# A change to a kernel

A Trainium2 kernel in Tile. Each change is traced through the code before it is run; then its result is given, and at the end why.

## The inputs

From the reference program:

~~~python
D_MODEL = 1024
BATCH = 1
SEQ = 512
DEPTH = 1
CHUNK = 64
POOL_WIDTH = 1024
POOL_WINDOWS = (2, 4, 8, 16)
POOL_GROUPS = len(POOL_WINDOWS)
POOL_GROUP_WIDTH = POOL_WIDTH // POOL_GROUPS
HGRN_WIDTH = 1024
HGRN_EXPAND = 128
HGRN_HEADS = HGRN_WIDTH // HGRN_EXPAND
HGRN_HEAD_V = HGRN_WIDTH // HGRN_HEADS
MIX_WIDTH = POOL_WIDTH + HGRN_WIDTH
IN_WIDTH = 2 * POOL_WIDTH + 4 * HGRN_WIDTH
EPS = 1e-6
GRID_W = 64
CTX_LEN = 256
D_MIX = D_MODEL
C_CONV = D_MIX // 2
CONV_K = 31
N_HEADS = 8
QK_NOPE = 64
QK_ROPE = 32
V_DIM = 64
Q_LORA = 384
KV_LORA = 256
D_FF = 2816
FFN_K = 3
Q_BLOCK = 128
ROPE_THETA = 10000.0
LN_EPS = 1e-5
ALPHA = (2 * DEPTH) ** 0.25
BETA = (8 * DEPTH) ** -0.25
D_IN = 2 * C_CONV + Q_LORA + KV_LORA + QK_ROPE
SOFTMAX_SCALE = (QK_NOPE + QK_ROPE) ** -0.5
_drawn_inputs = setup_inputs
def setup_inputs(seed=0):
    out = dict(first_inputs(seed))
    for name, value in second_inputs(seed + 1).items():
        if name != "x":
            out[name + "_2"] = value
    return out
def setup_inputs(seed=0):
    import zlib
    import numpy as np
    out = dict(_drawn_inputs(seed))
    spreads = {}
    factors = {'ada_b': 4.357,
     'pool_scale': 5.366,
     'hgrn_norm_w': 4.186,
     'norm_post_w': 3.524,
     'ctx_2': 7.958,
     'b_ada_2': 3.485,
     'conv_dw_b_2': 8.0,
     'conv_ln_g_2': 7.4,
     'conv_ln_b_2': 40.026,
     'q_norm_g_2': 8.0,
     'kv_norm_g_2': 8.0,
     'b_o_2': 5.389,
     'ln1_b_2': 2.683,
     'ffn_dw_b_2': 8.0,
     'b_down_2': 5.698,
     'ln2_b_2': 2.823}
    for name, (base, spread) in spreads.items():
        noise = np.random.default_rng([zlib.crc32(name.encode()), seed]).standard_normal(out[name].shape)
        drawn = base * np.exp(spread * noise) if base else spread * noise
        out[name] = __import__('jax').numpy.asarray(drawn.astype(out[name].dtype))
    for name, factor in factors.items():
        out[name] = (out[name] * factor).astype(out[name].dtype)
    return out
~~~

## The kernel

This version passes the check below. Parts that the changes do not touch are left out, as marked.

~~~python
import concourse.bass as bass
import concourse.tile as tile
from concourse import mybir
F32 = mybir.dt.float32
F32R = mybir.dt.float32r
U8 = mybir.dt.uint8
AF = mybir.ActivationFunctionType
ALU = mybir.AluOpType
AX = mybir.AxisListType
PSUM = bass.MemoryType.PSUM
S = 512
D = 1024
P = 128
KD = D // P
NT = S // P
HEADS = 8
CTX = 256
NCT = CTX // P
NKT = NCT + NT
QL = 384
KVL = 256
DFF = 2816
NFF = DFF // P
CONVK = 31
PADC = 16
VPW = 15 + S + 15
POOLW = (2, 4, 8, 16)
PADP = 16
EPS = 1e-6
LN_EPS = 1e-5
ALPHA = float(2.0 ** 0.25)
SM_SCALE = float(96.0 ** -0.5)
LEVELS = (1, 2, 4, 8, 16, 32, 64)
COLS = {}
def _cols(name, n, _at=[0]):
    COLS[name] = (_at[0], n)
    _at[0] += n
    return _at[0]
for _n, _k in (("c", 8), ("c2", 8), ("cc", 8), ("npw", 8), ("ab", 24), ("lbp", 8), ("hnw", 1),
               ("psc", 8), ("b2", 48), ("cw", 4 * CONVK), ("cb", 4), ("clg", 4), ("clb", 4),
               ("qg", 3), ("kg", 2), ("l1g", 8), ("l1b", 8), ("fw", 3 * 2 * NFF), ("fb", 2 * NFF)):
    NCOL = _cols(_n, _k)
ROWS = ("ab_gate", "npost", "b2_g1", "b2_g2", "b_o", "l1g", "l1b", "b_down", "l2g", "l2b")
class Kern:
    def __init__(self, tc, a):
        self.tc, self.nc, self.a = tc, tc.nc, a
        self.items, self.emitted, self.subs, self.taken = [], 0, [], 0
        self.LA = 2
        self.bg, self.turn, self.width = [], 0, 1
        self.spent, self.period = 0.0, 1.3
        self.slots, self.unfinished, self.age = {}, [], 99
    def stage(self, ap):
        n = ap.shape[-1]
        p = self.stages[self.emitted % len(self.stages)]
        st = p.tile([P, 2048], F32, tag="st", bufs=2, name=f"st{self.emitted}")
        self.nc.sync.dma_start(st[:, :n], ap)
        return st
    def add_w(self, ap, sub, where="ring"):
        self.items.append(("w", ap, sub, where))
    def add_fn(self, *fns):
        self.items += [("fn", fn) for fn in fns]
    def emit_next(self):
# ... lines 63 to 68 left out
        _, ap, sub, where = it
# ... lines 70 to 72 left out
        pool, tag, bufs = self.slots[where]
        for j in range(ap.shape[-1] // sub):
            hi = pool.tile([P, 1024], F32R, tag=tag, bufs=bufs, name=f"wh{i}_{j}")
            lo = pool.tile([P, 1024], F32R, tag=tag, bufs=bufs, name=f"wl{i}_{j}")
            self.split(hi[:, :sub], lo[:, :sub], st[:, j * sub:(j + 1) * sub])
            self.subs.append((hi, lo))
    def ahead(self, n):
        while len(self.subs) < self.taken + n and self.emitted < len(self.items):
            self.emit_next()
    def fns(self):
        while self.emitted < len(self.items) and self.items[self.emitted][0] == "fn":
            self.emit_next()
        self.finish()
    def w(self, la=None):
        self.ahead(1 + (self.LA if la is None else la))
        r = self.subs[self.taken]
        self.subs[self.taken] = None
        self.taken += 1
        return r
    def tick(self):
        if self.bg:
            g = self.bg[self.turn % min(self.width, len(self.bg))]
            self.turn += 1
            if next(g, self) is self:
                self.bg.remove(g)
    def drain(self, n=0):
        while len(self.bg) > n:
            self.tick()
    def pass_time(self, t):
        self.spent += t
        while self.spent >= self.period:
            self.spent -= self.period
            self.tick()
    def mm3(self, out, L, R, first, last):
        mm = self.nc.tensor.matmul
        mm(out, L[0], R[0], start=first, stop=False)
        mm(out, L[0], R[1], start=False, stop=False)
        mm(out, L[1], R[0], start=False, stop=last)
        self.pass_time(out.shape[-1] * (0.65 / 512))
    def ps(self, name):
        return self.p_ps.tile([P, 512], F32, tag="ps", name=name)
    def pz(self, name):
        return self.p_ps.tile([P, 512], F32, tag="z", name=name)
    def small(self, tag, name, n=1):
        return self.p_small.tile([P, n], F32, tag=tag, name=name)
    def col(self, name, i=0, n=1):
        o = COLS[name][0] + i
        return self.cols[:, o:o + n]
    def row(self, t, name, tag=None, bufs=1):
        if tag is not None:
            t = t.tile([P, D], F32, tag=tag, bufs=bufs, name=f"row_{name}")
        i = ROWS.index(name)
        self.nc.sync.dma_start(t, self.a["rows"][i:i + 1, :].to_broadcast([P, D]))
        return t
    def split(self, hi, lo, src):
        self.nc.scalar.activation(hi, src, AF.Copy)
        self.nc.vector.tensor_tensor(lo, src, hi.bitcast(F32), ALU.subtract)
    def rstd(self, out, ssq, scale, eps, n=1):
        self.nc.vector.tensor_scalar(out, ssq, scale, eps, ALU.mult, ALU.add)
        self.nc.gpsimd.tensor_tensor(out, out, self.mhalf[:, :n], ALU.pow)
    def bn(self, name):
        return self.small("bn", f"bn_{name}", 12)
    def ln_scale(self, name, st, n):
        mv = self.small("mv", f"mv_{name}", 2)
        self.nc.vector.bn_aggr(mv, st[:, :6 * n])
        rs = self.small("rs", f"rs_{name}")
        self.rstd(rs, mv[:, 1:2], 1.0, LN_EPS)
        return mv[:, 0:1], rs
    def ln_apply(self, name, dst, src, mean, rs):
        nm = self.small("nm", f"nm_{name}")
        self.nc.vector.tensor_scalar(nm, mean, rs, -1.0, ALU.mult, ALU.mult)
        self.nc.scalar.activation(dst, src, AF.Identity, bias=nm, scale=rs)
    def ln_apply2(self, name, t, mean, rs):
        self.nc.vector.tensor_scalar(t[:, :512], t[:, :512], mean, rs, ALU.subtract, ALU.mult)
        self.ln_apply(name, t[:, 512:], t[:, 512:], mean, rs)
    def stats(self, st, i, src):
        self.nc.vector.bn_stats(st[:, 6 * i:6 * i + 6], src)
    def ada_sum(self, name, ap, cvec):
        nc = self.nc
        st = self.stage(ap).rearrange("p (k n) -> p k n", k=KD)
        acc = [self.p_small.tile([P, 256], F32, tag="acc", bufs=3, name=f"acc_{name}_{ci}") for ci in range(len(cvec))]
        for ci, cv in enumerate(cvec):
            nc.vector.tensor_scalar(acc[ci], st[:, 0, :], self.cs[:, cv:cv + 1], None, ALU.mult)
        for k in range(1, KD):
            for ci, cv in enumerate(cvec):
                nc.vector.scalar_tensor_tensor(acc[ci], st[:, k, :], self.cs[:, cv + k:cv + k + 1], acc[ci], ALU.mult, ALU.add)
        return acc
    def finish(self, keep=0, age=0):
        u = self.unfinished
        while u and (sum(x[0] for x in u) > keep or u[0][1] <= self.emitted - age):
            u.pop(0)[2]()
    def ada_cols(self, name, ap, cvec, use):
        n = len(cvec)
        def fn():
            self.finish(3 - n, 99)
            acc = self.ada_sum(name, ap, cvec)
            def end():
                pt = self.ps(f"pc_{name}")
                for ci in range(n):
                    for j in range(2):
                        self.nc.tensor.matmul(pt[:, j * n + ci:j * n + ci + 1], acc[ci][:, j * P:(j + 1) * P], self.ones[:, 0:1], start=True, stop=True)
                for ci in range(n):
                    use(ci, pt[:, ci:ci + 1], pt[:, n + ci:n + ci + 1])
            self.unfinished.append((n, self.emitted, end))
        return fn
    def ada_pair(self, name, ap, use):
        nc = self.nc
        state = {}
        def half(h):
            st = self.stage(ap[h]).rearrange("p (k n) -> p k n", k=4)
            if h == 0:
                state["acc"] = self.p_f.tile([P, 512], F32, tag="accp", bufs=2, name=f"acc_{name}")
            acc = state["acc"]
            for kk in range(4):
                k = 4 * h + kk
                if k == 0:
                    nc.vector.tensor_scalar(acc, st[:, kk, :], self.cs[:, k:k + 1], None, ALU.mult)
                else:
                    nc.vector.scalar_tensor_tensor(acc, st[:, kk, :], self.cs[:, k:k + 1], acc, ALU.mult, ALU.add)
        def end():
            pt = self.ps(f"pc_{name}")
            for j in range(4):
                nc.tensor.matmul(pt[:, j:j + 1], state["acc"][:, j * P:(j + 1) * P], self.ones[:, 0:1], start=True, stop=True)
            use(pt)
        return [lambda: half(0), lambda: half(1)], end
    def ada_row(self, name, ap, cv, use):
        def fn():
            self.finish(2, 99)
            acc, = self.ada_sum(name, ap, (cv,))
            def end():
                pt = self.ps(f"pb_{name}")
                self.nc.tensor.matmul(pt[:, :256], self.ones, acc, start=True, stop=True)
                use(pt[:, :256])
            self.unfinished.append((1, self.emitted, end))
        return fn
    def build(self):
        tc, nc, a = self.tc, self.nc, self.a
        from contextlib import ExitStack
        def pool(name, stack, space=None, bufs=1):
            kw = {} if space is None else {"space": space}
            return stack.enter_context(tc.tile_pool(name=name, bufs=bufs, reuse_waits="tile", **kw))
        with ExitStack() as es:
# ... lines 215 to 221 left out
            with ExitStack() as s1:
                self.p_ps = pool("psA", s1, PSUM, 4)
                with ExitStack() as s2:
                    self.p_mix = pool("mix", s2)
                    self.slots["mix"] = (self.p_mix, "mx", 14)
                    self.mix = [None] * 16
                    with ExitStack() as s3:
                        self.p_f = pool("p0", s3)
                        self.stages = [self.p_stage, self.p_f]
                        z6 = self.start()
                    self.stages = [self.p_stage]
                    with ExitStack() as s3:
                        self.p_f = pool("p1", s3)
                        self.mixer(z6)
                    self.p_f = pool("p1o", s2)
                    self.slots["hx"] = (self.p_f, "hx", 4)
                    cn = self.phase_wout()
                s3 = es.enter_context(ExitStack())
                self.p_2 = pool("p2", s3)
                with ExitStack() as s4:
                    self.p_f = pool("p2i", s4)
                    self.phase2_in(cn)
            with ExitStack() as s1:
                self.p_ps = pool("psB", s1, PSUM, 2)
                self.p_ps2 = pool("psB2", s1, PSUM, 3)
                with ExitStack() as s4:
                    self.p_f = pool("p2a", s4)
                    self.attention()
            s3.close()
            self.p_ps = pool("psC", es, PSUM, 4)
            with ExitStack() as s4:
                self.p_f = pool("p3", s4)
                self.slots["wx"] = (self.p_f, "wx", 8)
                up = self.phase_wo()
            self.p_f = pool("p4", es)
            self.phase_ffn(up)
    def constants(self):
        nc, a, pc = self.nc, self.a, self.p_const
        self.cols = pc.tile([P, NCOL], F32, name="cols")
        nc.sync.dma_start(self.cols, a["cols"])
        self.ident = pc.tile([P, P], F32, name="ident")
        nc.sync.dma_start(self.ident, a["ident"])
        self.ones = pc.tile([P, P], F32, name="ones")
        nc.vector.memset(self.ones, 1.0)
        self.mhalf = pc.tile([P, 4], F32, name="mhalf")
        nc.vector.memset(self.mhalf, -0.5)
        self.mask = pc.tile([P, len(LEVELS), 256], U8, name="mask")
        self.rc = pc.tile([P, 4, 16], F32, name="rc")
        self.cosn = pc.tile([P, NT, 16], F32, name="cosn")
        self.sinn = pc.tile([P, NT, 16], F32, name="sinn")
        self.krs = pc.tile([P, NKT, 32], F32, name="krs")
        self.H = self.p_H.tile([P, KD, 2, S], F32R, name="H")
        self.g1 = self.p_H.tile([P, D], F32, name="g1")
        self.g2 = self.p_H.tile([P, D], F32, name="g2")
        self.scr = [[nc.dram_tensor(f"scr{i}_{m}", [P, D], F32, kind="Internal").ap() for m in range(NT)] for i in range(2)]
    def late_constants(self):
        nc, a = self.nc, self.a
        st = self.p_stage.tile([P, 2048], F32, tag="st", bufs=2, name="maskf")
        nc.sync.dma_start(st[:, :448], a["mask"])
        nc.gpsimd.tensor_copy(self.mask.rearrange("p l (c t) -> p l c t", c=NT),
                              st[:, :448].rearrange("p (l t) -> p l t", t=64)[:, :, None, :].to_broadcast([P, len(LEVELS), NT, 64]))
        nc.sync.dma_start(self.rc, a["rc"])
        nc.sync.dma_start(self.cosn, a["cosn"])
        nc.sync.dma_start(self.sinn, a["sinn"])
    def schedule(self):
        nc, a, pc = self.nc, self.a, self.p_const
        A = self.A = pc.tile([P, 8], F32, name="A")
        B = self.B = pc.tile([P, 8], F32, name="B")
        self.A1 = pc.tile([P, 2, 16], F32, name="A1")
        self.A3 = pc.tile([P, 16], F32, name="A3")
        b1 = pc.tile([P, 8], F32, name="b1")
        b21 = pc.tile([P, 16], F32, name="b21")
# ... lines 294 to 297 left out
        def use_ada1(j):
            def use(pt):
                for i in range(2):
                    k = 2 * j + i
                    nc.scalar.activation(A[:, k:k + 1], pt[:, 2 * i:2 * i + 1], AF.Identity, bias=b1[:, k:k + 1], scale=self.col("npw", k))
                    nc.scalar.activation(B[:, k:k + 1], pt[:, 2 * i + 1:2 * i + 2], AF.Identity, bias=self.col("ab", k))
            return use
        def use_sc1(k):
            def use(ci, sc, sh):
                ts(self.A1[:, ci, k:k + 1], sc, b21[:, k:k + 1], None, ALU.add)
                ts(self.A1[:, ci, 8 + k:9 + k], sh, self.col("b2", k), None, ALU.add)
            return use
        def use_sc2(k):
            def use(ci, sc, sh):
                t = self.small("t2", f"t2_{k}", 2)
                ts(t[:, 0:1], sc, b21[:, 8 + k:9 + k], None, ALU.add)
                ts(t[:, 1:2], sh, self.col("b2", 24 + k), None, ALU.add)
                nc.vector.tensor_tensor(self.A3[:, k:k + 1], t[:, 0:1], self.col("l1g", k), ALU.mult)
                nc.vector.scalar_tensor_tensor(self.A3[:, 8 + k:9 + k], t[:, 0:1], self.col("l1b", k), t[:, 1:2], ALU.mult, ALU.add)
            return use
        def use_gate(j):
            def use(pt):
                g = self.gw[:, j * 256:(j + 1) * 256]
                nc.vector.tensor_tensor(g, pt, g, ALU.add)
                nc.vector.tensor_tensor(g, g, self.row_np[:, j * 256:(j + 1) * 256], ALU.mult)
            return use
        def use_g(which, j):
            def use(pt):
                g = (self.g1 if which == 1 else self.g2)[:, j * 256:(j + 1) * 256]
                nc.vector.tensor_tensor(g, pt, g, ALU.add)
            return use
# ... lines 329 to 342 left out
        for j in range(3, 24):
            self.add_w(wi[j - 3], 1024)
            if fill:
                self.add_fn(fill.pop(0))
            if j >= 17 and j % 2 == 1:
                self.add_w(a["pool_w"][(j - 17) // 2], 512)
                self.add_fn(adg1[(j - 17) // 2])
        for j in range(8):
            self.add_w(a["w_out"][j], 1024, "ring" if j < 7 else "mix")
            if 1 <= j < 5:
                self.add_fn(adg[j - 1])
        self.add_w(a["w_kv2"][:, :1728], 864, "mix")
        self.add_w(a["w_kv2"][:, 1728:], 576)
        self.add_w(a["w_u2"][0], 1024)
        self.add_w(a["w_u2"][1], 1024)
        self.add_w(a["w_ukv"], 1024)
        for j in range(2):
            self.add_w(a["w_cq2"][j], 768)
        self.add_w(a["w_u2"][2], 1024)
        self.add_w(a["w_uq"][:, 0:1536], 768)
        self.add_w(a["w_uq"][:, 1536:2304], 768)
        self.add_w(a["w_u2"][3], 1024)
        self.adg2 = adg2
    def schedule2(self):
        a = self.a
        for j in range(4):
            self.add_w(a["w_o"][j], 1024, "ring" if j < 3 else "wx")
        for j in range(22):
            self.add_w(a["w_up"][j], 1024, "wx" if j < 1 else "ring")
            if 4 <= j < 8:
                self.add_fn(self.adg2[j - 4])
        for n in range(2):
            for j in range(6):
                u = a["w_down"][n * 6 + j]
                self.add_w(u if j < 5 else u[:, :1024], 1024)
    def start(self):
        nc, a, pc, pf, H = self.nc, self.a, self.p_const, self.p_f, self.H
        self.cs = pc.tile([P, 24], F32, name="cs")
        nc.scalar.activation(self.cs, self.col("c", 0, 24), AF.Sigmoid)
        nc.vector.tensor_tensor(self.cs, self.cs, self.col("c", 0, 24), ALU.mult)
        lb = self.lb = pc.tile([P, 8], F32, name="lb")
        oml = self.oml = pc.tile([P, 8], F32, name="oml")
        lt = pc.tile([P, 3, 8], F32, name="lt")
# ... lines 386 to 394 left out
        for m in range(NT):
            if m == 3:
                self.emit_next()
            t = pf.tile([P, D], F32, tag="x", bufs=4, name=f"x{m}")
# ... lines 399 to 402 left out
        ssq = pc.tile([P, 8], F32, name="ssq")
        for m in range(NT):
            for j in range(2):
                sq = pf.tile([P, S], F32, tag="sq", name=f"sq{m}_{j}")
# ... lines 407 to 417 left out
        def take_x(n):
            for k in range(len(xT), n):
                t = pf.tile([P, S], F32, tag="xT", bufs=8, name=f"xTs{k}")
                nc.scalar.activation(t, pts[k], AF.Copy)
                xT.append(t)
        for j in range(-1, 4):
            if j < 3:
                take_x(2)
                self.ad1_end[j + 1]()
                for k in (2 * j + 2, 2 * j + 3):
                    hf = pf.tile([P, S], F32, tag="hf", bufs=2, name=f"hf{k}")
# ... lines 429 to 443 left out
    def fi(self, name, n=S):
        return self.p_f.tile([P, PADP + S], F32, tag="fi", bufs=8, name=name)[:, :n]
    def fh(self, name, n=S):
        return self.p_f.tile([P, PADP + S], F32, tag="fh", bufs=8, name=name)[:, :n]
    def kq(self, name):
        return self.p_f.tile([P, S], F32, tag="kq", bufs=4, name=name)
    def ztile(self, name, psum=None):
        w, H = self.w(), self.H
        z = (psum or self.pz)(f"z_{name}")
        for k in range(KD):
            self.mm3(z, [t[:, k * P:(k + 1) * P] for t in w], (H[:, k, 0, :], H[:, k, 1, :]), k == 0, k == KD - 1)
        return z
    def zhalves(self, names):
        H = self.H
        ws = [self.w(0) for _ in names]
        zs = [self.pz(f"z_{n}") for n in names]
        def half(i, m):
            ms = slice(m * 256, (m + 1) * 256)
            for k in range(KD):
                self.mm3(zs[i][:, ms], [t[:, k * P:(k + 1) * P] for t in ws[i]], (H[:, k, 0, ms], H[:, k, 1, ms]), k == 0, k == KD - 1)
        return zs, half
    def take_f(self, h, z):
        f = self.fi(f"f{h}")
        self.nc.scalar.activation(f, z, AF.Sigmoid)
        self.nc.scalar.activation(f, f, AF.Identity, bias=self.lb[:, h:h + 1], scale=self.oml[:, h:h + 1])
        return f
    def take_q(self, h, z):
        q = self.fi(f"q{h}")
        self.nc.scalar.activation(q, z, AF.Copy)
        return q
    def take_g(self, name, z):
        g = self.fi(f"g{name}")
        self.nc.scalar.activation(g, z, AF.Sigmoid)
        self.nc.vector.tensor_tensor(g, z, g, ALU.mult)
        return g
    def put_mix(self, i, src):
        if i in (6, 7):
            hi, lo = self.H[:, i, 0, :], self.H[:, i, 1, :]
        else:
            t = self.p_mix.tile([P, 1024], F32R, tag="mx", bufs=14, name=f"mix{i}")
            hi, lo = t[:, :512], t[:, 512:]
        self.split(hi, lo, src)
        self.mix[i] = (hi, lo)
# ... lines 487 to 490 left out
        nc.scalar.activation(kr, f, AF.Copy, bias=1.0, scale=-1.0)
# ... lines 492 to 502 left out
        tv, to = f, 0
# ... lines 504 to 559 left out
    def mixer(self, z6):
        nc, pf, H = self.nc, self.p_f, self.H
        V = self.Vm = [pf.tile([P, D], F32, tag="V", bufs=NT, name=f"V{m}") for m in range(NT)]
        def vhalf(n):
            pts = [self.pz(f"v{n}_{m}") for m in range(NT)]
            for s in range(4):
                w = self.w()
                for m in range(NT):
                    for kk in range(2):
                        k = 2 * s + kk
                        self.mm3(pts[m], (H[:, k, 0, m * P:(m + 1) * P], H[:, k, 1, m * P:(m + 1) * P]),
                                 [t[:, kk * 512:(kk + 1) * 512] for t in w], k == 0, k == KD - 1)
            for m in range(NT):
                nc.scalar.activation(V[m][:, n * 512:(n + 1) * 512], pts[m], AF.Copy)
        def fqg(h):
            f = self.take_f(h, self.ztile(f"f{h}"))
            q = self.take_q(h, self.ztile(f"q{h}"))
            return self.head(h, f, q, self.take_g(f"h{h}", self.ztile(f"g{h}")))
# ... lines 578 to 590 left out
    def pool_branch(self):
        nc, pf = self.nc, self.p_f
        self.row(self.g1, "b2_g1")
        L = PADP + S
        for g in range(4):
# ... lines 596 to 606 left out
            for k in range(2):
# ... lines 608 to 617 left out
                dr = pf.tile([P, 2, S], F32R, tag="dr", name=f"dr{g}_{k}")
# ... lines 619 to 625 left out
    def to_H(self, name, ms, src, A, B, dst=None):
# ... lines 627 to 630 left out
        for b in range(KD // nk):
            pt = self.ps(f"tH_{name}{ms[0]}_{b}")
            hf = self.p_f.tile([P, S], F32, tag="hf", bufs=2, name=f"hf_{name}{ms[0]}_{b}")
# ... lines 634 to 649 left out
        def part(pt, w, s, m):
            for kk in range(2):
                k = 2 * s + kk
                self.mm3(pt, lhs(k, m), [t[:, kk * 512:(kk + 1) * 512] for t in w], k == 0, k == nk - 1)
# ... lines 654 to 671 left out
    def phase_wout(self):
        nc, a, pf, H = self.nc, self.a, self.p_f, self.H
        tt, stt = nc.vector.tensor_tensor, nc.vector.scalar_tensor_tensor
        gw = self.gw = pf.tile([P, D], F32, tag="gw", name="gw")
        self.row(gw, "ab_gate")
        self.row_np = self.row(pf, "npost", "rown")
        hc = [pf.tile([P, 2, 2, CTX], F32R, tag="hx", bufs=4, name=f"hc{k}") for k in range(4)]
        for i in range(NCT):
            t = pf.tile([P, D], F32, tag="cx", bufs=2, name=f"cx{i}")
# ... lines 681 to 686 left out
        ssy = self.p_const.tile([P, 2, NT], F32, name="ssy")
        def half0(left):
            out = []
            for m in range(NT):
                y = pf.tile([P, S], F32, tag="yl", bufs=4, name=f"yl{m}")
                nc.scalar.activation(y, left[m], AF.Square, accum_out=ssy[:, 0, m:m + 1])
                tt(y, left[m], gw[:, :512], ALU.mult)
                out.append(y)
            return out
        korder = list(range(8, 16)) + list(range(8))
        def lhs(k, m):
            return [t[:, m * P:(m + 1) * P] for t in self.mix[korder[k]]]
        ys = []
        def beside(m, i):
            if (m, i) == (3, 2):
                T([0, 1])
        def T(m):
            self.to_H("n", m, [ys[i] for i in m], self.A1[:, 0, 0:8], self.A1[:, 0, 8:16])
        for m, yl, yr in self.proj_N("wo1", lhs, 16, half0, 4, 3, beside):
            xt = pf.tile([P, D], F32, tag="cx", bufs=2, name=f"xr{m}")
            nc.sync.dma_start(xt, a["x"][m * P:(m + 1) * P, :])
            y = pf.tile([P, D], F32, tag="y", bufs=3, name=f"y{m}")
# ... lines 709 to 728 left out
        cn = [self.kv_norm("c", i, pc[i], i) for i in range(NCT)]
        def latent(m):
            pt = self.pz(f"ckl{m}")
            for k in range(KD):
                self.mm3(pt[:, :288], (H[:, k, 0, m * P:(m + 1) * P], H[:, k, 1, m * P:(m + 1) * P]),
                         [t[:, k % 3 * 288:k % 3 * 288 + 288] for t in wk[k // 3]], k == 0, k == KD - 1)
            cn.append(self.kv_norm("l", m, pt, NCT + m))
# ... lines 736 to 742 left out
    def kv_norm(self, name, i, pt, at):
        nc = self.nc
        ss = self.small("rs", f"ssk{name}{i}")
        t = self.p_f.tile([P, KVL], F32, tag="ck", bufs=4, name=f"cn{name}{i}")
        nc.scalar.activation(t, pt[:, :256], AF.Square, accum_out=ss)
        self.rstd(ss, ss, 1.0 / KVL, LN_EPS)
        nc.scalar.activation(t, pt[:, :256], AF.Copy, scale=ss)
        nc.vector.tensor_copy(self.krs[:, at, :], pt[:, 256:288])
        return t
    def kv_T(self, name, cn, out):
        for k in range(2):
            pT = self.ps(f"ckT{name}{k}")
            for i, t in enumerate(cn):
                self.nc.tensor.transpose(pT[:, i * P:(i + 1) * P], t[:, k * P:(k + 1) * P], self.ident)
            self.nc.scalar.activation(out[k], pT[:, :len(cn) * P], AF.Copy, scale=self.col("kg", k))
    def kv_proj(self, lhs):
        nc, pf = self.nc, self.p_f
        wk, wv = self.w(0), self.w()
        pend = None
        for i in range(NKT):
# ... lines 763 to 765 left out
            kn = pf.tile([P, HEADS, 96], F32, tag="kn", bufs=2, name=f"kn{i}")
# ... lines 767 to 775 left out
        return pend
    def heads_T(self, name, src, dst, c):
        nc = self.nc
        for g in range(2):
            pt = self.ps(f"hT_{name}_{g}")
            for h in range(4):
                nc.tensor.transpose(pt[:96, h * P:(h + 1) * P], src[:, 4 * g + h, :], self.ident)
            o = dst[:96, 4 * g:4 * g + 4, c * P:(c + 1) * P]
            nc.scalar.activation(o, pt[:96, :].rearrange("p (h t) -> p h t", h=4), AF.Copy)
    def rope(self, name, v, cos, sin, shape):
        ts = [self.p_f.tile([P] + shape, F32, tag="rp", bufs=4, name=f"rp{name}{i}") for i in range(4)]
        x1, x2 = v[:, :, 0:16], v[:, :, 16:32]
        tt = self.nc.gpsimd.tensor_tensor
        tt(ts[0], x1, cos, ALU.mult)
        tt(ts[1], x2, sin, ALU.mult)
        tt(ts[2], x2, cos, ALU.mult)
        tt(ts[3], x1, sin, ALU.mult)
        tt(x1, ts[0], ts[1], ALU.subtract)
        tt(x2, ts[2], ts[3], ALU.add)
    def gate(self, j, za, zg):
        nc, pf, p2 = self.nc, self.p_f, self.p_2
        vp = p2.tile([P, VPW], F32, tag="vp", bufs=4, name=f"vp{j}")
        nc.vector.memset(vp[:, 0:15], 0.0)
        nc.vector.memset(vp[:, 15 + S:], 0.0)
        sg = pf.tile([P, S], F32, tag="hf", bufs=2, name=f"usg{j}")
        nc.scalar.activation(sg, zg, AF.Sigmoid)
        nc.vector.tensor_tensor(vp[:, 15:15 + S], za, sg, ALU.mult)
        ca = p2.tile([P, S], F32, tag="ca", bufs=4, name=f"ca{j}")
        self.vp.append(vp)
        self.ca.append(ca)
        self.bg.append(self.conv(j, vp, ca))
    def conv(self, j, vp, ca):
        nc = self.nc
        o = j * CONVK
        nc.scalar.activation(ca, vp[:, 0:S], AF.Identity, bias=self.col("cb", j), scale=self.col("cw", o))
        for t in range(1, CONVK):
            nc.vector.scalar_tensor_tensor(ca, vp[:, t:t + S], self.col("cw", o + t), ca, ALU.mult, ALU.add)
            yield
    def conv_norm(self):
        nc, H = self.nc, self.H
        yn = []
        for m in range(NT):
            pt = self.ps(f"cvt{m}")
            for j in range(4):
                nc.tensor.transpose(pt[:, j * P:(j + 1) * P], self.ca[j][:, m * P:(m + 1) * P], self.ident)
            yield
            st = self.bn(f"cv{m}")
            self.stats(st, 0, pt)
            t = self.vp[m][:, :S]
            self.ln_apply(f"cv{m}", t, pt, *self.ln_scale(f"cv{m}", st, 1))
            yn.append(t)
            yield
        for j in range(4):
            pt = self.ps(f"cvb{j}")
            for m in range(NT):
                nc.tensor.transpose(pt[:, m * P:(m + 1) * P], yn[m][:, j * P:(j + 1) * P], self.ident)
            yield
            nc.scalar.activation(self.ca[j], pt, AF.Silu, bias=self.col("clb", j), scale=self.col("clg", j))
            self.split(H[:, j, 0, :], H[:, j, 1, :], self.ca[j])
            yield
    def phase2_in(self, cn):
        nc, a, pf, H, p2 = self.nc, self.a, self.p_f, self.H, self.p_2
        self.width, self.period, self.spent = 1, 0.85, 0.0
        self.KT = p2.tile([P, HEADS, NKT * P], F32, tag="KT", name="KT")
        self.V = [p2.tile([P, 512], F32, tag="V", bufs=NKT, name=f"Vk{i}") for i in range(NKT)]
        self.QT = p2.tile([P, HEADS, S], F32, tag="QT", name="QT")
        self.ca, self.vp = [], []
        za = self.ztile("ua0")
        self.gate(0, za, self.ztile("ug0"))
        za = self.ztile("ua1")
        ckc = pf.tile([P, 2, 512], F32R, tag="ckc", name="ckc")
        self.split(ckc[:, 0, :], ckc[:, 1, :], self.g2[:, :512])
        ckl = [pf.tile([P, 2, S], F32R, tag="ckl", bufs=2, name=f"cklT{k}") for k in range(2)]
        tf = [pf.tile([P, S], F32, tag="hf", bufs=2, name=f"ckf{k}") for k in range(2)]
        self.kv_T("l", cn, tf)
        for k in range(2):
            self.split(ckl[k][:, 0, :], ckl[k][:, 1, :], tf[k])
        self.rope("k", self.krs[:, NCT:, :], self.cosn, self.sinn, [NT, 16])
        self.gate(1, za, self.ztile("ug1"))
        def lhs(k, i):
            if i < NCT:
                return [ckc[:, s, k * CTX + i * P:k * CTX + (i + 1) * P] for s in range(2)]
            return [ckl[k][:, s, (i - NCT) * P:(i - NCT + 1) * P] for s in range(2)]
        pend = self.kv_proj(lhs)
        pts = [self.pz(f"cq{m}") for m in range(NT)]
        for s in range(4):
            w = self.w()
            for m in range(NT):
                for kk in range(2):
                    k = 2 * s + kk
                    self.mm3(pts[m][:, :QL], (H[:, k, 0, m * P:(m + 1) * P], H[:, k, 1, m * P:(m + 1) * P]),
                             [t[:, kk * QL:(kk + 1) * QL] for t in w], k == 0, k == KD - 1)
            if s == 0:
                self.heads_T(*pend)
        cq = []
        for m in range(NT):
            ss = self.small("rs", f"ssq{m}")
            t = pf.tile([P, QL], F32, tag="cn", bufs=4, name=f"cqn{m}")
            nc.scalar.activation(t, pts[m][:, :QL], AF.Square, accum_out=ss)
            self.rstd(ss, ss, 1.0 / QL, LN_EPS)
            nc.scalar.activation(t, pts[m][:, :QL], AF.Copy, scale=ss)
            cq.append(t)
        za = self.ztile("ua2")
        cqT = []
        for k in range(3):
            pT = self.ps(f"cqT{k}")
            for m in range(NT):
                nc.tensor.transpose(pT[:, m * P:(m + 1) * P], cq[m][:, k * P:(k + 1) * P], self.ident)
            tf = pf.tile([P, S], F32, tag="hf", bufs=2, name=f"cqf{k}")
            nc.scalar.activation(tf, pT, AF.Copy, scale=self.col("qg", k))
            t = pf.tile([P, 2, S], F32R, tag="cqT", bufs=3, name=f"cqTs{k}")
            self.split(t[:, 0, :], t[:, 1, :], tf)
            cqT.append(t)
        self.gate(2, za, self.ztile("ug2"))
        wq = [self.w(0) for _ in range(3)]
        pend = None
        for m in range(NT):
            qn = pf.tile([P, HEADS, 96], F32, tag="kn", bufs=2, name=f"qn{m}")
            for g in range(2):
                pq = self.pz(f"pq{m}_{g}")
                for k in range(3):
                    self.mm3(pq[:, :384], (cqT[k][:, 0, m * P:(m + 1) * P], cqT[k][:, 1, m * P:(m + 1) * P]),
                             [t[:, g * 384:(g + 1) * 384] for t in wq[k]], k == 0, k == 2)
                nc.scalar.activation(qn[:, 4 * g:4 * g + 4, :], pq[:, :384].rearrange("p (h d) -> p h d", h=4), AF.Copy)
            self.rope(f"q{m}", qn[:, :, 64:96], self.cosn[:, m:m + 1, :].to_broadcast([P, HEADS, 16]),
                      self.sinn[:, m:m + 1, :].to_broadcast([P, HEADS, 16]), [HEADS, 16])
            if pend is not None:
                self.heads_T(*pend)
            pend = (f"q{m}", qn, self.QT, m)
        self.heads_T(*pend)
    def attention(self):
        nc, a, pf, H = self.nc, self.a, self.p_f, self.H
        self.row(self.g2, "b2_g2")
        self.schedule2()
        def scores(h, i):
            s = self.p_ps2.tile([P, 1024], F32, tag="ps2", name=f"s{h}_{i}")[:, :768]
            q = self.QT[:96, h, i * P:(i + 1) * P]
            nc.tensor.matmul(s[:, 0:512], q, self.KT[:96, h, 0:512], start=True, stop=True)
            nc.tensor.matmul(s[:, 512:768], q, self.KT[:96, h, 512:768], start=True, stop=True)
            sm = self.small("sm", f"sm{h}_{i}", 4)
            nc.vector.tensor_reduce(sm[:, 0:1], s, AX.X, ALU.max)
            nc.vector.tensor_scalar(sm[:, 1:2], sm[:, 0:1], -SM_SCALE, None, ALU.mult)
            p = pf.tile([P, 768], F32, tag="p", bufs=4, name=f"p{h}_{i}")
            nc.scalar.activation(p, s, AF.Exp, bias=sm[:, 1:2], scale=SM_SCALE, accum_out=sm[:, 2:3])
            nc.vector.reciprocal(sm[:, 3:4], sm[:, 2:3])
            nc.vector.tensor_scalar(p, p, sm[:, 3:4], None, ALU.mult)
            return p
        def probs_T(h, i, p, pT):
            t = self.p_ps2.tile([P, 1024], F32, tag="ps2", name=f"t{h}_{i}")[:, :768]
            for c in range(NKT):
                nc.tensor.transpose(t[:, c * P:(c + 1) * P], p[:, c * P:(c + 1) * P], self.ident)
            nc.scalar.activation(pT[:, :, i * P:(i + 1) * P], t.rearrange("p (c q) -> p c q", c=NKT), AF.Copy)
        ot = {}
        def pv(h, pT):
            o = self.ps(f"o{h}")
            for c in range(NKT):
                nc.tensor.matmul(o[:64, :], self.V[c][:, h * 64:(h + 1) * 64], pT[:, c, :], start=c == 0, stop=c == NKT - 1)
            j = h // 2
            if h % 2 == 0:
                ot[j] = pf.tile([P, S], F32, tag="ot", bufs=2, name=f"ot{j}")
            nc.scalar.activation(ot[j][(h % 2) * 64:(h % 2) * 64 + 64, :], o[:64, :], AF.Copy)
            if h % 2 == 1:
                self.split(H[:, 4 + j, 0, :], H[:, 4 + j, 1, :], ot[j])
        todo = [(h, i) for h in range(HEADS) for i in range(NT)]
        ps, pT = {}, {}
        LAG = 2
        for n in range(len(todo) + LAG):
            if n < len(todo):
                ps[n] = scores(*todo[n])
                self.pass_time(1.3)
                if n == 1:
                    za = self.ztile("ua3", self.ps)
                    self.gate(3, za, self.ztile("ug3", self.ps))
                    self.bg.append(self.conv_norm())
            m = n - LAG
            if m >= 0:
                h, i = todo[m]
                if i == 0:
                    pT[h] = pf.tile([P, NKT, S], F32, tag="pT", bufs=2, name=f"pT{h}")
                probs_T(h, i, ps.pop(m), pT[h])
                self.pass_time(0.65)
                if i == 0 and h > 0:
                    pv(h - 1, pT[h - 1])
                    self.pass_time(5.2)
        self.drain()
        pv(HEADS - 1, pT[HEADS - 1])
    def phase_wo(self):
        nc, a, pf, H = self.nc, self.a, self.p_f, self.H
        tt, stt = nc.vector.tensor_tensor, nc.vector.scalar_tensor_tensor
        gb = self.row(pf, "b_o", "r1")
        tt(gb, gb, self.g1, ALU.mult)
        r1 = []
        for m in range(NT):
            t = pf.tile([P, D], F32, tag="n", bufs=4, name=f"rn{m}")
            nc.sync.dma_start(t, self.scr[0][m])
            stt(t, t, ALPHA, gb, ALU.mult, ALU.add)
            r1.append(t)
        z, st = {}, {}
        def half(m, j, src):
            js = slice(512 * j, 512 * j + 512)
            tt(z[m][:, js], src, self.g1[:, js], ALU.mult)
            tt(z[m][:, js], z[m][:, js], r1[m][:, js], ALU.add)
            self.stats(st[m], j, z[m][:, js])
        def half0(left):
            for m in range(NT):
                z[m] = pf.tile([P, D], F32, tag="z", bufs=4, name=f"z{m}")
                st[m] = self.bn(f"m{m}")
                half(m, 0, left[m])
            return left
        def lhs(k, m):
            return H[:, k, 0, m * P:(m + 1) * P], H[:, k, 1, m * P:(m + 1) * P]
        def beside(m, i):
            if (m, i) == (3, 2):
                T([0, 1])
        def T(m):
            self.to_H("m", m, [z[i] for i in m], self.A3[:, 0:8], self.A3[:, 8:16])
        for m, _, zr in self.proj_N("wo2", lhs, 8, half0, 4, 2, beside):
            half(m, 1, zr)
            self.ln_apply2(f"m{m}", z[m], *self.ln_scale(f"m{m}", st[m], 2))
            nc.scalar.dma_start(self.scr[1][m], z[m])
        T([2])
        zs, part = self.zhalves([f"up{j}_{i}" for j in range(2) for i in range(2)])
        part(0, 0)
        part(1, 0)
        T([3])
        part(2, 0)
        part(3, 0)
        for i in range(4):
            part(i, 1)
        return zs
    def phase_ffn(self, first):
        nc, a, pf = self.nc, self.a, self.p_f
        act = []
        tt, stt = nc.vector.tensor_tensor, nc.vector.scalar_tensor_tensor
        for j in range(NFF):
            y = pf.tile([P, 2, S], F32, tag="t", bufs=4, name=f"fy{j}")
# ... lines 1012 to 1019 left out
            at = pf.tile([P, 2, S], F32R, tag="a", bufs=NFF, name=f"a{j}")
# ... lines 1021 to 1031 left out
        for m in range(NT):
            t = pf.tile([P, D], F32, tag="t", bufs=4, name=f"fz{m}")
# ... lines 1034 to 1038 left out
        def half(m, j, src):
            js = slice(512 * j, 512 * j + 512)
            tt(src, src, self.g2[:, js], ALU.mult)
            tt(z[m][:, js], z[m][:, js], src, ALU.add)
            self.stats(st[m], j, z[m][:, js])
        def half0(left):
            for m in range(NT):
                half(m, 0, left[m])
            return left
        def lhs(k, m):
            return act[k][:, 0, m * P:(m + 1) * P], act[k][:, 1, m * P:(m + 1) * P]
        for m, _, zr in self.proj_N("dn", lhs, NFF, half0, 3, 0, lambda m, i: None):
# ... lines 1051 to 1057 left out
def _tiles(w):
    k, m = w.shape
    return w.reshape(k // P, P, m // P, P).transpose(2, 1, 0, 3)
def _pairs(t):
    n, p, k, c = t.shape
    return t.reshape(n // 2, 2, p, k, c).transpose(0, 2, 1, 3, 4).reshape(n // 2, p, 2 * k * c)
def _rows(w, per=4):
    k, n = w.shape
    return w.reshape(k // P // per, per, P, n).transpose(0, 2, 1, 3).reshape(k // P // per, P, per * n)
def _ada(w, order):
    d, n = w.shape
    t = w.reshape(KD, P, n // P, P)[:, :, order, :].transpose(2, 1, 0, 3)
    n = len(order) // 2
    return t.reshape(n, 2, P, KD, P).transpose(0, 2, 3, 1, 4).reshape(n, P, KD * 256)
def _ada_pairs(w, order):
    d, n = w.shape
    t = w.reshape(KD, P, n // P, P)[:, :, order, :].reshape(2, 4, P, len(order) // 4, 512)
    return t.transpose(3, 0, 2, 1, 4).reshape(len(order) // 2, P, 2048)
def pack(i):
# ... lines 1077 to 1106 left out
    third = [g(h) for h in range(4, 8) for g in (f, q, gh)]
    last = [x for g in range(4) for x in (u(2 * g), u(2 * g + 1), gp(2 * g), gp(2 * g + 1))]
    v = w[:, 4096:5120]
    o["w_in0"] = t[first].transpose(2, 1, 0, 3).reshape(4, 2, P, 6 * P).transpose(0, 2, 1, 3).reshape(4, P, 12 * P)
    o["w_in"] = cat([_rows(v[:, :512]), _pairs(t[second]), _rows(v[:, 512:]), _pairs(t[third]), _pairs(t[last])])
    o["pool_w"] = i["pool_w"][0].reshape(4, 2, P, 256).transpose(0, 2, 1, 3).reshape(4, P, 512)
    wo = cat([i["w_out"][0][1024:], i["w_out"][0][:1024]])
    o["w_out"] = cat([_rows(wo[:, :512]), _rows(wo[:, 512:])])
    w2 = i["w_in_2"][0]
    t2 = _tiles(w2[:, :1024])
    o["w_u2"] = _pairs(t2[[x for j in range(4) for x in (j, 4 + j)]])
    o["w_cq2"] = _rows(w2[:, 1024:1024 + QL])
    o["w_kv2"] = _rows(w2[:, 1024 + QL:], KD)[0]
    uk = i["w_ukv_2"][0].reshape(KVL, HEADS, 2, 64).transpose(0, 2, 1, 3).reshape(2, P, 2, 512)
    o["w_ukv"] = uk.transpose(1, 2, 0, 3).reshape(P, 2048)
    o["w_uq"] = i["w_uq_2"][0].reshape(3, P, 768).transpose(1, 0, 2).reshape(P, 2304)
    w = i["w_o_2"][0]
    o["w_o"] = cat([_rows(w[:, :512]), _rows(w[:, 512:])])
    o["w_up"] = _pairs(_tiles(i["w_up_2"][0])[inter])
    w = i["w_down_2"][0].reshape(NFF, P, 2, 512).transpose(2, 1, 0, 3)
    wd = np.zeros((2, P, 24, 512), w.dtype)
    wd[:, :, :NFF] = w
    o["w_down"] = wd.reshape(2, P, 6, 4, 512).transpose(0, 2, 1, 3, 4).reshape(12, P, 2048)
    o["ident"] = np.eye(P, dtype=np.float32)
    mask = np.zeros((P, len(LEVELS), 64), np.float32)
    for li, cc in enumerate(LEVELS):
        for col in range(64):
            j = col // cc
            mask[2 * cc * j:2 * cc * j + cc, li, col] = 1
    o["mask"] = mask.reshape(P, -1)
    cnt = np.arange(1, 17, dtype=np.float32)
    rc = np.stack([np.float32(1) / np.minimum(cnt, np.float32(wd_)) for wd_ in POOLW])
# ... lines 1139 to 1145 left out
def kernel(**inputs):
    import numpy as np
    import concourse.bacc as bacc
    from concourse.bass_utils import run_bass_kernel_spmd as run
    arrays = pack(inputs)
    nc = bacc.Bacc("TRN2", target_bir_lowering=False, num_devices=1)
    args = {n: nc.dram_tensor(f"in_{n}", v.shape, mybir.dt.from_np(v.dtype), kind="ExternalInput").ap() for n, v in arrays.items()}
    args["out"] = nc.dram_tensor("out", [S, D], F32, kind="ExternalOutput").ap()
    with tile.TileContext(nc) as tc:
        Kern(tc, args).build()
    r = run(nc, [{f"in_{n}": v for n, v in arrays.items()}], core_ids=[0])
    return np.asarray(r.results[0]["out"]).reshape(1, S, D)
~~~

## The check

Each version is built for the chip and then run in the instruction-level simulator with its race detector on. The run must end, and the outputs must be finite and agree with the reference within bounds. A version can fail by a data race, a semaphore race, a deadlock, NaN or inf, wrong values, a read of memory that it has not written, or a refusal by the build. The simulator fills memory that was never written with NaN and refuses most reads of bytes that still belong to an earlier tile. Tile gives a tile its slot at its first write; tiles of one tag take their slots in the order in which the code first writes them, while other ready work may be reordered; a deadlock over slots is found when the kernel is built. The race detector takes semaphore waits and drains, with what follows from them, as order. Queue order serves between TensorE's matmuls and transposes, except in the row-tile case below; on another engine it does not order a compute instruction's write after an earlier compute instruction's read, whatever the distance. It also counts as data races, when nothing orders them, two engines on one PSUM bank and 32-partition quadrant, reads included; two matmuls from different row tiles of one tiling mode into one bank and quadrant; and two Pool instructions in which different Q7 cores both read or both write the same 16 partitions, the cores being counted from each operand's start partition. A wait on an engine's compute instruction covers its earlier compute instructions. Most reads of SBUF or PSUM bytes last written under another tensor's name are refused, padding included.

## Change 1, to the kernel above

~~~diff
--- before.py
+++ after.py
@@ -30,6 +30,7 @@
 LN_EPS = 1e-5
 ALPHA = float(2.0 ** 0.25)
 SM_SCALE = float(96.0 ** -0.5)
+OUT_ORDER = (4, 5, 6, 0, 1, 2, 3, 7)
 LEVELS = (1, 2, 4, 8, 16, 32, 64)
 COLS = {}
 def _cols(name, n, _at=[0]):
@@ -240,13 +241,13 @@
                 self.p_2 = pool("p2", s3)
                 with ExitStack() as s4:
                     self.p_f = pool("p2i", s4)
-                    self.phase2_in(cn)
+                    q3 = self.phase2_in(cn)
             with ExitStack() as s1:
                 self.p_ps = pool("psB", s1, PSUM, 2)
                 self.p_ps2 = pool("psB2", s1, PSUM, 3)
                 with ExitStack() as s4:
                     self.p_f = pool("p2a", s4)
-                    self.attention()
+                    self.attention(*q3)
             s3.close()
             self.p_ps = pool("psC", es, PSUM, 4)
             with ExitStack() as s4:
@@ -811,9 +812,9 @@
         for t in range(1, CONVK):
             nc.vector.scalar_tensor_tensor(ca, vp[:, t:t + S], self.col("cw", o + t), ca, ALU.mult, ALU.add)
             yield
-    def conv_norm(self):
-        nc, H = self.nc, self.H
-        yn = []
+    def conv_rows(self):
+        nc = self.nc
+        self.yn = []
         for m in range(NT):
             pt = self.ps(f"cvt{m}")
             for j in range(4):
@@ -823,16 +824,15 @@
             self.stats(st, 0, pt)
             t = self.vp[m][:, :S]
             self.ln_apply(f"cv{m}", t, pt, *self.ln_scale(f"cv{m}", st, 1))
-            yn.append(t)
+            self.yn.append(t)
             yield
-        for j in range(4):
-            pt = self.ps(f"cvb{j}")
-            for m in range(NT):
-                nc.tensor.transpose(pt[:, m * P:(m + 1) * P], yn[m][:, j * P:(j + 1) * P], self.ident)
-            yield
-            nc.scalar.activation(self.ca[j], pt, AF.Silu, bias=self.col("clb", j), scale=self.col("clg", j))
-            self.split(H[:, j, 0, :], H[:, j, 1, :], self.ca[j])
-            yield
+    def conv_out(self, j):
+        nc, H = self.nc, self.H
+        pt = self.ps(f"cvb{j}")
+        for m in range(NT):
+            nc.tensor.transpose(pt[:, m * P:(m + 1) * P], self.yn[m][:, j * P:(j + 1) * P], self.ident)
+        nc.scalar.activation(self.ca[j], pt, AF.Silu, bias=self.col("clb", j), scale=self.col("clg", j))
+        self.split(H[:, j, 0, :], H[:, j, 1, :], self.ca[j])
     def phase2_in(self, cn):
         nc, a, pf, H, p2 = self.nc, self.a, self.p_f, self.H, self.p_2
         self.width, self.period, self.spent = 1, 0.85, 0.0
@@ -875,35 +875,45 @@
             self.rstd(ss, ss, 1.0 / QL, LN_EPS)
             nc.scalar.activation(t, pts[m][:, :QL], AF.Copy, scale=ss)
             cq.append(t)
-        za = self.ztile("ua2")
+        za = self.ztile("ua2", self.ps)
         cqT = []
+        cq3 = p2.tile([P, 3, 2, P], F32R, name="cq3")
         for k in range(3):
             pT = self.ps(f"cqT{k}")
             for m in range(NT):
                 nc.tensor.transpose(pT[:, m * P:(m + 1) * P], cq[m][:, k * P:(k + 1) * P], self.ident)
             tf = pf.tile([P, S], F32, tag="hf", bufs=2, name=f"cqf{k}")
             nc.scalar.activation(tf, pT, AF.Copy, scale=self.col("qg", k))
-            t = pf.tile([P, 2, S], F32R, tag="cqT", bufs=3, name=f"cqTs{k}")
-            self.split(t[:, 0, :], t[:, 1, :], tf)
+            t = pf.tile([P, 2, 384], F32R, tag="cqT", bufs=3, name=f"cqTs{k}")
+            self.split(t[:, 0, :], t[:, 1, :], tf[:, :384])
+            self.split(cq3[:, k, 0, :], cq3[:, k, 1, :], tf[:, 384:])
             cqT.append(t)
         self.gate(2, za, self.ztile("ug2"))
+        za = self.ztile("ua3")
+        self.gate(3, za, self.ztile("ug3"))
+        self.bg.append(self.conv_rows())
         wq = [self.w(0) for _ in range(3)]
         pend = None
-        for m in range(NT):
-            qn = pf.tile([P, HEADS, 96], F32, tag="kn", bufs=2, name=f"qn{m}")
-            for g in range(2):
-                pq = self.pz(f"pq{m}_{g}")
-                for k in range(3):
-                    self.mm3(pq[:, :384], (cqT[k][:, 0, m * P:(m + 1) * P], cqT[k][:, 1, m * P:(m + 1) * P]),
-                             [t[:, g * 384:(g + 1) * 384] for t in wq[k]], k == 0, k == 2)
-                nc.scalar.activation(qn[:, 4 * g:4 * g + 4, :], pq[:, :384].rearrange("p (h d) -> p h d", h=4), AF.Copy)
-            self.rope(f"q{m}", qn[:, :, 64:96], self.cosn[:, m:m + 1, :].to_broadcast([P, HEADS, 16]),
-                      self.sinn[:, m:m + 1, :].to_broadcast([P, HEADS, 16]), [HEADS, 16])
+        for m in range(NT - 1):
+            ms = slice(m * P, (m + 1) * P)
+            n = self.queries(m, [(t[:, 0, ms], t[:, 1, ms]) for t in cqT], wq, self.pz, pf)
             if pend is not None:
                 self.heads_T(*pend)
-            pend = (f"q{m}", qn, self.QT, m)
+            pend = n
         self.heads_T(*pend)
-    def attention(self):
+        return [(cq3[:, k, 0, :], cq3[:, k, 1, :]) for k in range(3)], wq
+    def queries(self, m, cq, wq, psum, pool):
+        qn = pool.tile([P, HEADS, 96], F32, tag="kn", bufs=2 if m < NT - 1 else 1, name=f"qn{m}")
+        for g in range(2):
+            pq = psum(f"pq{m}_{g}")
+            for k in range(3):
+                self.mm3(pq[:, :384], cq[k],
+                         [t[:, g * 384:(g + 1) * 384] for t in wq[k]], k == 0, k == 2)
+            self.nc.scalar.activation(qn[:, 4 * g:4 * g + 4, :], pq[:, :384].rearrange("p (h d) -> p h d", h=4), AF.Copy)
+        self.rope(f"q{m}", qn[:, :, 64:96], self.cosn[:, m:m + 1, :].to_broadcast([P, HEADS, 16]),
+                  self.sinn[:, m:m + 1, :].to_broadcast([P, HEADS, 16]), [HEADS, 16])
+        return f"q{m}", qn, self.QT, m
+    def attention(self, *q3):
         nc, a, pf, H = self.nc, self.a, self.p_f, self.H
         self.row(self.g2, "b2_g2")
         self.schedule2()
@@ -944,10 +954,15 @@
                 ps[n] = scores(*todo[n])
                 self.pass_time(1.3)
                 if n == 1:
-                    za = self.ztile("ua3", self.ps)
-                    self.gate(3, za, self.ztile("ug3", self.ps))
-                    self.bg.append(self.conv_norm())
+                    last = self.queries(NT - 1, *q3, self.ps, self.p_2)
+                if n == 2:
+                    self.heads_T(*last)
             m = n - LAG
+            if n >= len(todo):
+                if n == len(todo):
+                    self.drain()
+                self.conv_out(2 * (n - len(todo)))
+                self.conv_out(2 * (n - len(todo)) + 1)
             if m >= 0:
                 h, i = todo[m]
                 if i == 0:
@@ -957,7 +972,6 @@
                 if i == 0 and h > 0:
                     pv(h - 1, pT[h - 1])
                     self.pass_time(5.2)
-        self.drain()
         pv(HEADS - 1, pT[HEADS - 1])
     def phase_wo(self):
         nc, a, pf, H = self.nc, self.a, self.p_f, self.H
@@ -983,6 +997,7 @@
                 half(m, 0, left[m])
             return left
         def lhs(k, m):
+            k = OUT_ORDER[k]
             return H[:, k, 0, m * P:(m + 1) * P], H[:, k, 1, m * P:(m + 1) * P]
         def beside(m, i):
             if (m, i) == (3, 2):
@@ -1120,7 +1135,7 @@
     uk = i["w_ukv_2"][0].reshape(KVL, HEADS, 2, 64).transpose(0, 2, 1, 3).reshape(2, P, 2, 512)
     o["w_ukv"] = uk.transpose(1, 2, 0, 3).reshape(P, 2048)
     o["w_uq"] = i["w_uq_2"][0].reshape(3, P, 768).transpose(1, 0, 2).reshape(P, 2304)
-    w = i["w_o_2"][0]
+    w = i["w_o_2"][0].reshape(KD, P, D)[list(OUT_ORDER)].reshape(D, D)
     o["w_o"] = cat([_rows(w[:, :512]), _rows(w[:, 512:])])
     o["w_up"] = _pairs(_tiles(i["w_up_2"][0])[inter])
     w = i["w_down_2"][0].reshape(NFF, P, 2, 512).transpose(2, 1, 0, 3)
~~~

### Trace

**Step 1. Hunks in order.**
- `OUT_ORDER` is a new permutation of 0..7.
- `build`: `phase2_in` returns `q3`, which is passed on to `attention`.
- `conv_norm` is split into the generator `conv_rows` (tag "ps", `self.yn`, `self.vp`) and the plain method `conv_out(j)` (tag "ps", `ca[j]`, `H[:, j]`).
- `phase2_in`: `ua2` moves from PSUM tag "z" to tag "ps". `cq3` [P,3,2,128] is new in `p_2`. `cqT` narrows to 384 columns. `ua3`/`ug3`, `gate(3)` and `conv_rows` now come before `wq = [self.w(0) ...]`. The query loop runs m = 0..2.
- `queries` is a new helper.
- `attention`: at n == 1 it runs `queries(3)` on `self.ps` and `p_2`, and at n == 2 `heads_T`. `conv_out` runs at n = 64 and 65, after a drain.
- `phase_wo.lhs` maps k through `OUT_ORDER`.
- `pack` permutes the 128-row blocks of `w_o_2`.

**Step 2. Output order.** `reshape(KD, P, D)[list(OUT_ORDER)]` puts block OUT_ORDER[k] at position k. `lhs` reads H block OUT_ORDER[k] at position k. For k=0 both give block 4, for k=3 both give 0, and for k=7 both give 7. The sum pairs the right rows, so the permutation closes.

**Step 3. Can `conv_rows` hold a psA tile across the closing of psA?** It yields between its transposes into `pt` and the read of `pt`, so it matters where it starts. `self.width` is 1, so `tick` always advances bg[0]. Each conv costs 30 yields and one finishing tick, so four cost 124 ticks before `conv_rows` begins. Time passed after `gate(0)` is:
- `ua1` and `ug1`: 10.4.
- `kv_proj`, partly left out: about 15.6 if it does six tiles of K and V over two k-blocks.
- The `cq` loop: 32 × 0.4875 = 15.6.
- `ua2`, `ug2`, `ua3`, `ug3`: 20.8.
- Three query tiles: 18 × 0.4875 = 8.8.

That totals about 71.2, and divided by 0.85 it is about 83 ticks, well under 124. `conv_rows` therefore starts inside attention, with psB. The overwrite of `vp[m]` comes after all four convs in program order, and Tile tracks that dependency.

**Step 4. PSUM slots.** `ua2` in tag "ps" stays live until `gate(2)`. `cqT0`, `cqT1` and `cqT2` take the other three of four slots, each read by its own activation. `ug2`, `ua3` and `ug3` use "z", whose four `cq` tiles have been read by then. In attention `queries` takes two "ps" slots of psB, each evacuated by a Copy, and `heads_T` follows at n == 2. No circular wait shows here.

**Step 5. Last query tile.** `cq3[:, k, 0/1, :]` is written by `split` from `tf[:, 384:]`, 128 columns, which are the rows of m = 3. `cqT` holds 384 columns and m = 0..2 reads 0:384. `qn3` is written whole: two groups of four heads by 96. `QT[:, :, 384:512]` is written by `heads_T` at n == 2, before `scores(0, 3)` at n == 3. The order holds.

**Step 6. Which weights does each `w()` return?** The stream is strictly ordered: `r = self.subs[self.taken]`, with `taken` rising by one. `subs` follows `items`, in `schedule`, which the diff does not touch:

`self.add_w(a["w_u2"][2], 1024)`
`self.add_w(a["w_uq"][:, 0:1536], 768)`
`self.add_w(a["w_uq"][:, 1536:2304], 768)`
`self.add_w(a["w_u2"][3], 1024)`

The alignment up to there, by takes, is:
- `w_u2[0]` gives 2 pairs, for ua0 and ug0.
- `w_u2[1]` gives 2, for ua1 and ug1.
- `w_ukv` gives 2, for `wk, wv`.
- `w_cq2` gives 2 × 2 = 4, for s = 0..3.
- `w_u2[2]` gives 2, for ua2 and ug2.

Next in the stream are three `w_uq` pairs (U0, U1, U2), then two from `w_u2[3]` (A3, G3). The old code took `wq` first (U0, U1, U2), and `ua3`, `ug3` later in attention (A3, G3). The new code takes `ztile("ua3")` → U0, `ztile("ug3")` → U1, and then `wq` → [U2, A3, G3]. Does any changed line reorder the items to suit? The `w_uq` line in `pack` is diff context and unchanged, and no hunk is in `schedule`. The takes and the stream disagree.

**Step 7. What does `ua3` read from U0?** `emit_next` creates `hi = pool.tile([P, 1024], ...)` and writes only `hi[:, :sub]` and `lo[:, :sub]`, with sub = 768. `ztile` reads `t[:, k * P:(k + 1) * P]` for k = 0..7:
- k=0 reads 0:128, which is written, though it is query weight.
- k=5 reads 640:768, the last written block.
- k=6 reads 768:896 and k=7 reads 896:1024. Nothing writes these under the name of U0's tile.

The slice stays inside the declared 1024 columns, so a shape check has nothing to refuse. The ring slot's last 256 columns hold either an earlier 1024-wide weight tile's bytes or nothing. Either is an illegal read, for hi and lo alike. `ug3` does the same with U1. This happens on every schedule, because the pairing is fixed in Python.

**Step 8. Could the build stop first over slots?** `ua3` and `ug3` take with LA = 2, so by `ug3` the items up to G3 are emitted. `wq` then holds three pairs (U2, A3, G3) until n == 1 of attention. No `w()` comes between those takes and that last use, so no ring tile that the code writes before that last use waits on them. The ring's buffer count is in left-out lines, but three held pairs equals what the old `wq` held. No deadlock is seen.

**Step 9. Space.** `p_2` grows by 3072 bytes for `cq3` and 3072 for `qn3` per partition, and `p2i` shrinks by 3072 through `cqT`. The total cannot be formed from the printed lines, and the growth is small. A refusal stays possible only weakly.

**Step 10. `conv_out`.** At n = 64 the drain finishes `conv_rows`, so `self.yn` has four entries. j = 0, 1 run at n = 64 and j = 2, 3 at n = 65. H blocks 0..3 had their last reader in `ztile("ug3")`, earlier in program order. This is sound.

**Step 11. Weighing.** The first certain fault is step 7: `ua3`'s matmuls at k = 6 read columns 768:896 of a weight tile filled only to 768. Wrong values would follow from the mismatched weights, but only at the final comparison, and the refused read is met earlier. The forecast is a read of memory that this tile never wrote.

Verdict before the run: it reads memory that it has not written, or goes out of bounds (chance of passing: 3 in 100).

### Result

The version read memory that it had not written, or went out of bounds.

~~~text
RuntimeError: Attempt to read data for sbuf tensor wh78_0_5122 (id: 638) accessed memory that's potentially conflicting with
  - wh73_1_4575 (line 76, 
~~~

## Trying a fix

Step 7 found it. `wh78_0` is the first `w_uq` high half, taken by `ztile("ua3")`; `wh73_1`, the second high half of `w_u2[1]`, likely left the unwritten columns' bytes. The message is cut after line 76. `schedule` must queue `w_u2[3]` before `w_uq`, matching the new takes.

~~~diff
--- before.py
+++ after.py
@@ -361,7 +361,7 @@
             self.add_w(a["w_cq2"][j], 768)
         self.add_w(a["w_u2"][2], 1024)
+        self.add_w(a["w_u2"][3], 1024)
         self.add_w(a["w_uq"][:, 0:1536], 768)
         self.add_w(a["w_uq"][:, 1536:2304], 768)
-        self.add_w(a["w_u2"][3], 1024)
         self.adg2 = adg2
     def schedule2(self):
~~~

`ua3` and `ug3` now take the two full 1024-column pairs, and `wq` takes the three 768-column pairs, of which only 768 columns are read. No tile size changes, and the failing version was built and reached its run, so space should hold. The three `wq` pairs stay in the ring until n == 1, with no `w()` between. A fault in `conv_rows`, the two "ps" slots of psB or the last query tile could still have been hidden. Chance of passing: 88 in 100.

The patched version passed the check.

The run confirms that the two stream positions were the fault, and the build that slots and space hold; the patched version was not run on a chip. The patch cures the mismatch and gives up no part of the change. That `wh78_0` is the first `w_uq` half rests on numbering in left-out lines, so the flat "is" about that name was likely, not shown; the mismatch itself follows from the printed `add_w` lines and takes.

## Why change 1 failed

The rule is in the code: `w()` hands out weights strictly in the order of `add_w`, whatever their width. Before the change `wq` came ahead of `ua3` and `ug3`, so the takes matched the stream. The unrepaired order would harm a chip too: the code multiplies query weights and stale bytes into `ua3`, and `wq` receives the wrong matrices.

The trace in hindsight. Steps 6 and 7 decided it. Recounted and holding: 124 ticks against about 83, 71.2 of time passed, 3072 bytes each for `cq3`, `qn3` and the `cqT` shrinkage. Steps 1 and 10 misplace `conv_out`: `todo` has 8 × 4 = 32 entries, so the drain and j = 0, 1 come at n = 32 and j = 2, 3 at n = 33, not at 64 and 65. The order that step 10 argues from is unchanged by this, and so is the verdict. Step 3 rested partly on a guess at left-out `kv_proj` lines (15.6), and steps 8 and 9 on an unseen ring count and an unformed space total. The patched version keeps the rest of the change, so the doubts about slots, space and the permuted output order are settled for the build and simulator.

To carry over. When a change moves a consumer of an in-order weight stream, replay the takes against the `add_w` order and compare the width each item fills with the width its new consumer reads.
